# A change to a kernel

A Trainium2 kernel in raw Bass. Each change is traced through the code before it is run; then its result is given, and at the end why.

## The inputs

From the reference program:

~~~python
D_MODEL = 1024
BATCH = 1
SEQ = 1024
DEPTH = 1
HEAD_DIM = 64
N_ATT_HEADS = 6
N_KV_GROUPS = 2
ATT_WIDTH = N_ATT_HEADS * HEAD_DIM
KV_WIDTH = N_KV_GROUPS * HEAD_DIM
N_IDX_HEADS = 8
IDX_DIM = 32
TOPK_MAX = 256
Q_BLOCK = 128
CONV_CHANNELS = 384
SHORT_CONV_K = 3
N_CROSS_HEADS = 4
CROSS_WIDTH = N_CROSS_HEADS * HEAD_DIM
MEM_LEN = 256
N_BRANCHES = 3
D_FF = 2816
FFN_CONV_K = 3
ROPE_THETA = 500000.0
ROPE_FRACTION = 4
NORM_EPS = 1e-6
PROJ_SIZES = (ATT_WIDTH, KV_WIDTH, KV_WIDTH, N_IDX_HEADS * IDX_DIM, IDX_DIM, N_IDX_HEADS,
              3 * CONV_CHANNELS, CROSS_WIDTH, N_BRANCHES * D_MODEL)
PROJ_WIDTH = sum(PROJ_SIZES)
N_MIXERS = 2
N_MEM = 256
MEM_HEADS = 4
MEM_HD = 64
SB_HEADS = 12
SB_HD = 64
SB_BLOCK = 128
HG_HEADS = 6
HG_DK = 128
HG_DV = 128
HG_CHUNK = 64
D_FF_2 = 4 * D_MODEL
D_MIX = SB_HEADS * SB_HD + MEM_HEADS * MEM_HD
SB_PROJ = 3 * SB_HEADS * SB_HD + MEM_HEADS * MEM_HD
N_LAYERS_A = (DEPTH + N_MIXERS - 1) // N_MIXERS
LN_EPS = 1e-5
def setup_inputs(seed=0):
    out = dict(first_inputs(seed))
    for name, value in second_inputs(seed + 1).items():
        if name != "x":
            out[name + "_2"] = value
    return out
def setup_inputs(seed=0):
    import zlib
    import numpy as np
    out = dict(_drawn_inputs(seed))
    spreads = {}
    factors = {'b_gate': 8.0, 'g_mem': 8.0, 'g_ffn': 4.074, 'g_final': 2.702, 'ln_ffn_b_2': 2.782}
    for name, (base, spread) in spreads.items():
        noise = np.random.default_rng([zlib.crc32(name.encode()), seed]).standard_normal(out[name].shape)
        drawn = base * np.exp(spread * noise) if base else spread * noise
        out[name] = __import__('jax').numpy.asarray(drawn.astype(out[name].dtype))
    for name, factor in factors.items():
        out[name] = (out[name] * factor).astype(out[name].dtype)
    return out
~~~

## The kernel

This version passes the check below. Parts that the changes do not touch are left out, as marked.

~~~python
from contextlib import ExitStack
import numpy as np
import concourse.bass as bass
from concourse import mybir
F32 = mybir.dt.float32
F32R = mybir.dt.float32r
ACT = mybir.ActivationFunctionType
ALU = mybir.AluOpType
AX = mybir.AxisListType
P = 128
S = 1024
D = 1024
KB = D // P
TB = S // P
MEM = 256
HD = 64
ATT_H, GROUPS = 6, 2
IDX_H, IDX_D = 8, 32
TOPK = 256
# ... lines 20 to 26 left out
SCALE = HD ** -0.5
IDX_SCALE = (IDX_H * IDX_D) ** -0.5
NEG = -1e30
TAKEN = -3e38
# ... lines 31 to 42 left out
T_FF = T_WO + KB
FULL, REST = FB // FG, FB % FG
# ... lines 45 to 54 left out
FF_USES = 2 * FG + KB
U_KV2 = T_FF + FULL * FF_USES
# ... lines 57 to 63 left out
for _name, _n in (("g_mix", KB), ("g_mem", KB), ("g_ffn", KB), ("g_final", KB), ("ln1_g", KB),
                  ("ln1_b", KB), ("ln2_g", KB), ("ln2_b", KB), ("b_gate", 3 * KB), ("taps_short", 9),
                  ("pick_wi", IDX_H), ("taps_ff", 6 * FB)):
    SMALL[_name] = _at
# ... lines 68 to 75 stand in the diff
HEAD_STEPS = 12
PAIR_STEPS = 2 * HEAD_STEPS
STICK_STEPS = SB_H * HEAD_STEPS
TURN_LAG, PV_LAG = 6, 8
STRIPS = 7
# ... lines 81 to 87 left out
    for _n in range(24):
# ... lines 89 to 98 left out
def score_at(i):
    return P * (i * (i + 1) // 2)
# ... lines 101 to 104 left out
def build(nc, io, out):
    with ExitStack() as ctx:
        base = (nc.sbuf_base + 31) // 32 * 32
        def at(name, shape, dtype, kib):
            return nc.alloc_sbuf_tensor_at(name, shape, dtype, offset=base + int(kib * 1024))
        def sem(name):
            return ctx.enter_context(nc.semaphore(name))
        def pair(name):
            return [sem(f"{name}{s}") for s in range(2)]
# ... lines 114 to 118 left out
        T = at("T", [P, 4, S], F32, 88)
        mats = {name: at(name, [P, P], F32, 104 + 0.5 * n) for n, name in enumerate(MATRICES)}
        ident, ones = mats["ident"], mats["ones"]
# ... lines 122 to 125 left out
        Y0 = 112
        k_f = at("k_f", [P, S], F32, Y0)
        q_f = at("q_f", [P, 3, S], F32, Y0 + 4)
        v_f = at("v_f", [P, TB, P], F32, Y0 + 16)
        score = at("score", [P, score_at(TB)], F32, Y0 + 20)
# ... lines 131 to 145 left out
        qi_hi, qi_lo = (at(n, [P, 2, IDX_S], F32R, 88 + 6 * m) for m, n in enumerate(("qi_hi", "qi_lo")))
        ki_hi, ki_lo = (at(n, [P, S], F32R, Y0 + 98 + 4 * m) for m, n in enumerate(("ki_hi", "ki_lo")))
        stack_in = at("stack_in", [P, 4 * STACK], F32, Y0 + 36)
        stack_mats = at("stack_mats", [P, 4, STACK], F32R, Y0 + 106)
        ki_stack = at("ki_stack", [P, S], F32R, Y0 + 46)
        qi_stack = at("qi_stack", [P, IDX_H, IDX_S], F32R, Y0 + 50)
        yc_hi = at("yc_hi", [P, 3, S], F32R, Y0 + 74)
# ... lines 153 to 161 stand in the diff
        qc2_f = at("qc2_f", [P, 2, S], F32, Y0 + 38)
        y2_f = at("y2_f", [P, KB, S], F32, Y0 + 38)
        qs_hi, qs_lo, ks = (at(n, [P, 3, S], F32R, Y0 + 12 * m) for m, n in enumerate(("qs_hi", "qs_lo", "ks")))
# ... lines 165 to 169 left out
        out_low = at("out_low", [HD, 2, 512], F32, Y0 + 104)
        stay = [at(f"stay{n}", [P, 512], F32, kib) for n, kib in enumerate((96, 98, 100, 102, 107, Y0 + 36, Y0 + 108))]
# ... lines 172 to 175 left out
        row_max, neg_max = tiny[:, 0:8], tiny[:, 8:16]
        row_sum, inv_sum = tiny[:, 16:24], tiny[:, 24:32]
# ... lines 178 to 181 left out
        dense = ctx.enter_context(nc.psum_tensor("dense", [P, 2, S], F32))
        side = ctx.enter_context(nc.psum_tensor("side", [P, 2, S], F32))
        weights_loaded = [sem(f"weights_loaded{r}") for r in range(RAW)]
        weights_rounded, weights_split = sem("weights_rounded"), sem("weights_split")
        tile_done, first_done = sem("tile_done"), sem("first_of_two_done")
        sums_free = pair("sums_free")
        consts_in, tables_in, x_back, out_stored = sem("consts_in"), sem("tables_in"), sem("x_back"), sem("out_stored")
        x_loaded = [sem(f"x_loaded{c}") for c in range(4)]
        mem_loaded, mem2_loaded = sem("mem_loaded"), sem("mem2_loaded")
        met = {e: sem(f"met_{e}") for e in ("pe", "act", "dve")}
        squares, squares_used = sem("squares_ready"), sem("squares_used")
        sum_ready, own_ready = sem("sum_ready"), sem("own_sums_ready")
        std_ready, diag_ready, spread_ready = sem("std_ready"), sem("diagonals_ready"), sem("spread_ready")
        scaled, shifted = sem("scaled_ready"), sem("shifted_ready")
        centred = sem("centred_ready")
        parts = {n: (sem(n + "_rounded"), sem(n + "_split")) for n in (
            "h", "mem", "ym", "yc", "ya", "merged", "h2", "hidden", "x2", "mem2", "y2", "x3", "hidden2")}
        yc_ready = sem("conv_out_ready")
        turned, roped, turn_free = sem("proj_turned"), sem("proj_rotated"), pair("turn_free")
        idx_round, idx_split, stacked, stack_copied = (sem("index_rounded"), sem("index_split"), sem("index_stacked"),
                                                       sem("index_stack_copied"))
        idx_ready, rel_ready, rel_used = sem("index_products"), sem("relu_ready"), sem("relu_used")
# ... lines 204 to 209 stand in the diff
        att_sums, att_free, merged_sum = sem("att_out_ready"), pair("att_out_free"), sem("merged_ready")
        tap_ready, taps_done, acted = sem("first_tap_ready"), sem("taps_done"), sem("hidden_gate_ready")
        product_ready, squared = sem("hidden_product_ready"), sem("hidden_squared")
        v_copied, v_turned, v_rounded, v_split = (sem("stick_values_copied"), sem("stick_values_turned"),
                                                  sem("stick_values_rounded"), sem("stick_values_split"))
        half_done = sem("stick_half_done")
        q_rounded, q_split, k_rounded, k_split = (sem("stick_q_rounded"), sem("stick_q_split"), sem("stick_k_rounded"),
                                                  sem("stick_k_split"))
        z_ready, stay_ready, scanned, w_ready = (sem("z_ready"), sem("stay_ready"), sem("stay_scanned"),
                                                 sem("stick_weights_ready"))
        w_turned, w_round, w_split = sem("stick_weights_turned"), sem("stick_weights_rounded"), sem("stick_weights_split")
        pv_done, low_ready, y_copied = sem("stick_pv_done"), sem("stick_low_parts_ready"), sem("stick_heads_copied")
        x_spilled, x_returned = sem("x_spilled"), [sem(f"x_returned{n}") for n in range(2)]
        spill_gate = nc.dram_tensor("spill_gate", [KB, P, S], F32).ap()
# ... lines 224 to 229 stand in the diff
            return side[:, 0, 512 * (m % 2) + c0:512 * (m % 2) + 512]
        def z_bank(n):
            return side[:, 1, 512 * (n % 2):512 * (n % 2) + chunk(n)[5]]
        def project_bank(p, c, half):
            return dense[:, 1 if p == 0 and c == 1 else 0, 512 * half:512 * half + 512]
# ... lines 235 to 242 left out
        def meet(eng, me, count):
            count[0] += 1
            eng.drain().then_inc(met[me], 1)
            for other in met:
                if other != me:
                    eng.wait_ge(met[other], count[0])
# ... lines 249 to 273 left out
        def _(pool):
            def split(t, r, loads):
                pool.wait_ge(weights_loaded[r], loads)
                pool.tensor_tensor(w_hi[:, r % 2, :], raw[:, r, :], zero[:, 0:1].broadcast_to([P, D]), ALU.add).then_inc(weights_rounded, 1)
# ... lines 278 to 281 left out
            pool.drain()
# ... lines 283 to 298 left out
            def split_part(t, part):
# ... lines 300 to 311 left out
                done = pool.tensor_tensor(w_lo[:, t % 2, half], raw[:, t % RAW, half], w_hi[:, t % 2, half].bitcast(F32),
                                          ALU.subtract)
                if part == 3:
                    done.then_inc(weights_split, 1)
            def stick_steps():
                for n in range(STICK_STEPS):
                    w, width = weights_of(n), chunk(n)[5]
                    pool.wait_ge(scanned, n + 1)
                    pool.tensor_tensor(w[:, 0:width - 1], w[:, 0:width - 1], stay[n % STRIPS][:, 1:width], ALU.mult
                                       ).then_inc(w_ready, 1)
                    if n in SPLIT_W:
# ... lines 323 to 333 stand in the diff
                pool.tensor_tensor(w_lo[:, t % 2, :], raw[:, t % RAW, :], w_hi[:, t % 2, :].bitcast(F32), ALU.subtract
                                   ).then_inc(weights_split, 1)
            split_tiles(T_KV2 + 4, T_SB + 3)
# ... lines 337 to 339 left out
        def _(pe):
            met_n, norm_n = [0], {"sq": 0, "mean": 0, "diag": 0}
# ... lines 342 to 358 left out
            def tile(t, u, hi=a_hi, lo=a_lo, blocks=KB, width=S, at_block=0, ready=None, i=0, per=(0, 0),
# ... lines 360 to 364 left out
                product(t % 2, halves(dense, s, width), hi, lo, blocks, at_block, ready).then_inc(done, 1)
# ... lines 366 to 482 left out
            def probs_turn(n, n0, blocks):
                pe.wait_ge(lg_p, n0 + n + 1)
                if n >= 2:
                    pe.wait_ge(lg_oc, n0 + n - 1)
                for b in range(blocks):
                    last = pe.transpose(dense[:, n % 2, b * P:b * P + P], T[:, n % 2, b * P:b * P + P], ident[:, :])
                last.then_inc(lg_t, 1)
            def memory(u_kv, qc, n0):
                emptied(pe, u_kv + 2)
                emptied(pe, u_kv + 3)
                for mt in range(2):
                    for j in range(2):
                        last = pe.transpose(side[:, 0, mt * MEM + j * P:mt * MEM + j * P + P],
                                            vm_t[:, j, mt * P:mt * P + P], ident[:, :])
                last.then_inc(mturned, 1)
                meet(pe, "pe", met_n)
                for n in range(TB + 2):
                    if n < TB:
                        if n >= 2:
                            pe.wait_ge(lg_exp, n0 + n - 1)
                        for h in range(4):
                            o = 512 * (h % 2) + MEM * (h // 2)
                            r = slice(HD * (h % 2), HD * (h % 2) + HD)
                            last = pe.matmul(side[:, n % 2, o:o + MEM], qc[r, h // 2, n * P:n * P + P], km_f[r, h // 2, :],
                                             start=h < 2, stop=True, skip_group_check=True)
                        last.then_inc(lg_ready, 1)
                    if 1 <= n <= TB:
                        probs_turn(n - 1, n0, KB)
                    if n >= 2:
                        b = n - 2
                        pe.wait_ge(lg_tc, n0 + b + 1)
                        for h in range(4):
                            q = 2 * (h % 2) + h // 2
                            for mt in range(2):
                                last = pe.matmul(dense[:, b % 2, h * P:h * P + P], vm_f[:, mt, h // 2 * P:h // 2 * P + P],
                                                 T[:, 2 + b % 2, (2 * q + mt) * P:(2 * q + mt) * P + P],
                                                 start=h == 0 and mt == 0, stop=mt == 1, skip_group_check=True)
                        last.then_inc(lg_o, 1)
                meet(pe, "pe", met_n)
# ... lines 522 to 524 left out
            def gate_blocks(i):
                for j in range(2):
                    for c in range(4):
# ... lines 528 to 530 left out
                        else:
                            if isinstance(i, int) and j == 0:
                                pe.wait_ge(parts["yc"][1], 3)
                                pe.wait_ge(parts["ym"][1], 2)
                            tile(t, t, hi=yc_hi, lo=yc_lo, blocks=3, i=i, per=(8, 8), done=first_done)
                            if not isinstance(i, int):
                                pe.wait_ge(branch_free[j], i)
# ... lines 538 to 564 stand in the diff
                t = T_ATT + n
                tile(t, t, hi=ya_hi, lo=ya_lo, blocks=3, done=first_done)
                if n >= 2:
                    pe.wait_ge(att_free[n % 2], n // 2)
                product(t % 2, halves(side, n % 2), ya_hi, ya_lo, 3, at_block=3).then_inc(tile_done, 1)
            for n in range(KB):
                if n == 0:
                    two_tiles(T_WO, T_WO, parts["merged"][1], lag=4)
# ... lines 573 to 603 left out
            h2 = parts["h2"][1]
            hidden = parts["hidden"][1]
            repeat(pe, FULL, feed(T_FF, T_FF, 2 * FG, hidden, FG, (FF_TILES, FF_USES), h2, 0))
            for n in range(4):
                tile(T_KV2 + n, U_KV2 + n, hi=m_hi, lo=m_lo, width=MEM, ready=parts["mem2"][1] if n == 0 else None)
            feed(T_REST, U_REST, 2 * REST, hidden, REST, (0, 0), None, FULL * FG)(0, behind=squares_part)
            rms(S, begin=KB - 2)
# ... lines 611 to 617 stand in the diff
                    if half == 0:
                        pe.wait_ge(weights_split, t + 1)
                    if c == 0 and p:
                        pe.wait_ge(v_split, 2 * p - 1 + half)
# ... lines 622 to 625 left out
                o, x = project_bank(p, c, half), slice(512 * half, 512 * half + 512)
# ... lines 627 to 663 left out
            def values(u):
                head, kind, b = u // HEAD_STEPS, u % HEAD_STEPS // 4, 3 - u % 4
                c0, kb = P * b if kind < 2 else 0, b + 4 * (kind == 1)
                first = u % 4 == 0 and kind < 2
# ... lines 668 to 712 left out
        def _(act):
            met_n, norm_n = [0], {"used": 0, "own": 0, "scaled": 0}
# ... lines 715 to 755 left out
            def memory_copy(t, u, n, qc):
                act.wait_ge(tile_done, t + 1)
                dst, width = (km_f[:, n, :], MEM) if n < 2 else (vm_t[:, n - 2, :], MEM) if n < 4 else (qc[:, n - 4, :], S)
                act.activation(dst, dense[:, u % 2, 0:width], ACT.Copy).then_inc(sums_free[u % 2], 1)
            act.activation(ki_hi[:, :], ki_f[:, :], ACT.Copy).then_inc(idx_round, 1)
            for t in range(2):
                act.activation(qi_hi[:, t, :], qi_f[:, t, TOPK:S], ACT.Copy).then_inc(idx_round, 1)
            for n in range(IDX_H + 1):
                act.wait_ge(stacked, n + 1)
                act.activation(ki_stack[0:STACK, :] if n == 0 else qi_stack[0:STACK, n - 1, :],
                               side[0:STACK, n % 2, 0:S if n == 0 else IDX_S], ACT.Copy).then_inc(stack_copied, 1)
            for n in range(IDX_STEPS):
# ... lines 768 to 771 left out
                act.activation(T[:, n % 2, 0:P * (i + 1)], side[:, n % 2, 0:P * (i + 1)], ACT.Relu).then_inc(rel_ready, 1)
# ... lines 773 to 775 left out
            def memory(yf, y0, n0):
                meet(act, "act", met_n)
                for n in range(TB + 2):
                    if n < TB:
                        act.wait_ge(lg_max, n0 + n + 1)
                        if n >= 2:
                            act.wait_ge(lg_t, n0 + n - 1)
                        for q in range(4):
                            e = 4 * (n % 2) + q
                            last = act.activation(T[:, n % 2, q * MEM:q * MEM + MEM], side[:, n % 2, q * MEM:q * MEM + MEM],
                                                  ACT.Exp, bias=neg_max[:, e:e + 1], scale=SCALE,
                                                  accum_out=row_sum[:, e:e + 1])
                        last.then_inc(lg_exp, 1)
                    if 1 <= n <= TB:
                        copy_turned(n - 1, n0, S)
                    if n >= 2:
                        b = n - 2
                        act.wait_ge(lg_o, n0 + b + 1)
                        heads = dense[:, b % 2, 0:512].rearrange("p (j e q) -> p j e q", j=2, e=2)
                        for e in range(2):
                            r = slice(HD * e, HD * e + HD)
                            last = act.activation(yf[r, y0:y0 + 2, b * P:b * P + P], heads[r, :, e, :], ACT.Copy)
                        last.then_inc(lg_oc, 1)
            def copy_turned(n, n0, width):
                act.wait_ge(lg_t, n0 + n + 1)
                if n >= 2:
                    act.wait_ge(lg_o, n0 + n - 1)
                act.activation(T[:, 2 + n % 2, 0:width], dense[:, n % 2, 0:width], ACT.Copy).then_inc(lg_tc, 1)
            memory(ym_f, 0, 0)
            act.drain()
# ... lines 806 to 811 stand in the diff
                if j:
                    act.wait_ge(conv_used, j)
                act.activation(T[:, 0, :], dense[:, t % 2, :], ACT.Copy).then_inc(sums_free[t % 2], 1)
                act.wait_ge(yc_ready, j + 1)
                act.activation(yc_hi[:, j, :], T[:, 2, :], ACT.Copy).then_inc(parts["yc"][0], 1)
            def gate_blocks(i):
                first = isinstance(i, int)
                for j in range(2):
                    t = T_GATE + 4 * j
                    for c in range(3):
                        b = SMALL["b_gate"] + 3 * j + c
                        act.activation(bias_now[:, :], small[:, b:b + 1] if first else small[:, bass.ds(i * 6 + b, 1)], ACT.Copy)
                        act.drain()
# ... lines 825 to 832 left out
                        act.drain()
                        if c == 0:
                            act.dma_start(spill_gate[bass.ds(i * 2 + j, 1)].rearrange("a p s -> p (a s)")
                                          if not first else spill_gate[j], T[:, j, :]).then_inc(gate_spilled[j], 16)
                    act.wait_ge(part_ready, i * 2 + (j + 1))
                    act.dma_start(spill_part[bass.ds(i * 2 + j, 1)].rearrange("a p s -> p (a s)")
                                  if not first else spill_part[j], gates[:, 2 * j, :]).then_inc(part_spilled[j], 16)
# ... lines 840 to 843 left out
            meet(act, "act", met_n)
            def fetch(j):
                act.dma_start(back[:, 2 * (j % 2), :], spill_gate[j]).then_inc(fetched[j % 2], 16)
# ... lines 847 to 871 stand in the diff
                    fetch(j + 2)
                act.activation(a_hi[:, j, :], T[:, j % 2, :], ACT.Copy).then_inc(parts["merged"][0], 1)
                if j in (KB // 2 - 2, KB - 2):
                    half = slice(0, KB // 2) if j < KB // 2 else slice(KB // 2, KB)
# ... lines 876 to 880 left out
            act.activation(m_hi[:, :, :], m_in[:, :, :], ACT.Copy).then_inc(parts["mem2"][0], 1)
            def gated(i, t0, n_f, f0, per):
                cols = SMALL["taps_ff"] + 6 * f0
                act.drain()
                act.activation(taps_act[:, 0:6 * n_f], small[:, bass.ds(i * (6 * FG) + cols, 6 * n_f)]
                               if not isinstance(i, int) else small[:, cols:cols + 6 * n_f], ACT.Copy)
                act.drain()
                for f in range(n_f):
                    for c in range(2):
# ... lines 890 to 893 left out
                        if f >= 2 or not isinstance(i, int) or f0:
                            act.wait_ge(parts["hidden"][1] if c == 0 else product_ready, i * FG + (f0 + f - 1))
                        act.activation(T[:, slot, :], dense[:, u % 2, :], ACT.Copy,
                                       scale=taps_act[:, 6 * f + 3 * c + 2:6 * f + 3 * c + 3]).then_inc(tap_ready, 1)
# ... lines 898 to 900 left out
                    act.activation(b_hi[:, f, :], T[:, 2 * (f % 2), :], ACT.Copy).then_inc(parts["hidden"][0], 1)
            gu = [T_FF]
            repeat(act, FULL, lambda i: gated(i, T_FF, FG, 0, FF_TILES))
            for n in range(5):
                if n < 4:
# ... lines 906 to 909 left out
                    act.activation(w_hi[:, t % 2, :], raw[:, t % RAW, :], ACT.Copy).then_inc(weights_rounded, 1)
                if n:
                    memory_copy(T_KV2 + n - 1, U_KV2 + n - 1, n - 1, None)
# ... lines 913 to 915 left out
            root(TB, EPS_RMS)
            round_scaled(a_hi, lambda k: x_res[:, k, :], "x2")
            for n in range(2):
# ... lines 919 to 925 stand in the diff
                src, x = project_bank(p, 0, half), slice(512 * half, 512 * half + 512)
                if half:
                    act.wait_ge(tile_done, T_SB + 3 * p + 1)
                else:
                    act.wait_ge(half_done, 3 * p + 1)
                for e in range(2):
                    if 2 * p + e >= 3:
                        act.wait_ge(z_ready, HEAD_STEPS * (2 * p + e - 2))
                    for d in range(2):
                        last = act.activation(qs_hi[HD * d:HD * d + HD, (2 * p + e) % 3, x], src[HD * e:HD * e + HD, :], ACT.Copy,
                                              scale=SCALE)
# ... lines 937 to 947 left out
            def copy_values(p, half):
# ... lines 949 to 952 left out
                act.activation(sv_t[:, 512 * half:512 * half + 512], project_bank(p, 2, half), ACT.Copy).then_inc(v_copied, 1)
# ... lines 954 to 1021 left out
        def _(dve):
            met_n, norm_n = [0], {"sum": 0, "std": 0, "shift": 0}
# ... lines 1024 to 1085 left out
            dve.tensor_tensor(ki_lo[:, :], ki_f[:, :], ki_hi[:, :].bitcast(F32), ALU.subtract).then_inc(idx_split, 1)
# ... lines 1087 to 1091 left out
            for n in range(IDX_STEPS):
                i, h = TOPK // P + n // IDX_H, n % IDX_H
                w = P * (i + 1)
                sc = score[:, score_at(i):score_at(i) + w]
                dve.wait_ge(rel_ready, n + 1)
                if h == 0:
                    dve.tensor_scalar(sc, T[:, n % 2, 0:w], wi_f[:, i, h:h + 1], None, ALU.mult).then_inc(rel_used, 1)
                else:
                    dve.drain()
                    dve.scalar_tensor_tensor(sc, T[:, n % 2, 0:w], wi_f[:, i, h:h + 1], sc, ALU.mult, ALU.add
                                             ).then_inc(rel_used, 1)
            dve.drain()
# ... lines 1104 to 1106 left out
            dve.drain()
            def topk_round():
                for i in range(TOPK // P, TB):
                    dve.max(best[:, i - TOPK // P, :], score[:, score_at(i):score_at(i + 1)])
                dve.drain()
                for i in range(TOPK // P, TB):
                    sc = score[:, score_at(i):score_at(i + 1)]
                    dve.match_replace(sc, best[:, i - TOPK // P, :], sc, TAKEN)
                dve.drain()
            def memory(n0, layer):
                dve.wait_ge(mturned, layer + 1)
                dve.tensor_copy(vm_f[:, :, :], side[:, 0, 0:512].rearrange("p (m d) -> p m d", m=2))
                meet(dve, "dve", met_n)
                for n in range(TB):
                    e = 4 * (n % 2)
                    dve.wait_ge(lg_ready, n0 + n + 1)
                    dve.tensor_reduce(row_max[:, e:e + 4], side[:, n % 2, :].rearrange("p (q m) -> p q m", q=4), AX.X,
                                      ALU.max)
                    dve.drain()
                    dve.tensor_scalar(neg_max[:, e:e + 4], row_max[:, e:e + 4], -SCALE, None, ALU.mult
                                      ).then_inc(lg_max, 1)
                    dve.wait_ge(lg_exp, n0 + n + 1)
                    dve.reciprocal(inv_sum[:, e:e + 4], row_sum[:, e:e + 4])
                    dve.drain()
                    for q in range(4):
                        pq = T[:, n % 2, q * MEM:q * MEM + MEM]
                        last = dve.tensor_scalar(pq, pq, inv_sum[:, e + q:e + q + 1], None, ALU.mult)
                    last.then_inc(lg_p, 1)
            memory(0, 0)
# ... lines 1136 to 1141 stand in the diff
                    topk_round()
                emptied(dve, t)
                dve.wait_ge(tile_done, t + 2)
                dve.tensor_tensor(T[:, 1, :], dense[:, (t + 1) % 2, :], T[:, 0, :], ALU.mult
                                  ).then_inc(sums_free[(t + 1) % 2], 1)
                dve.drain().then_inc(conv_used, 1)
                dve.tensor_scalar(T[:, 2, :], T[:, 1, :], par("taps_short", 3 * j + 2), None, ALU.mult)
                for d in (1, 2):
                    dve.drain()
                    dve.scalar_tensor_tensor(T[:, 2, d:S], T[:, 1, 0:S - d], par("taps_short", 3 * j + 2 - d), T[:, 2, d:S],
                                             ALU.mult, ALU.add)
                dve.drain()
# ... lines 1154 to 1156 left out
                dve.drain().then_inc(yc_ready, 1)
                low((yc_hi[:, j, :], yc_lo[:, j, :]), j, T[:, 2, :], "yc", j + 1)
            def gate_blocks(i):
                for j in range(2):
# ... lines 1161 to 1166 left out
                    dve.wait_ge(first_done, i * 2 + (j + 1))
                    dve.tensor_tensor(g1, dense[:, (t + 3) % 2, :], g1, ALU.mult).then_inc(sums_free[(t + 3) % 2], 1)
                    dve.wait_ge(tile_done, i * 8 + (t + 4))
                    dve.tensor_tensor(g2, side[:, j, :], g2, ALU.mult).then_inc(branch_free[j], 1)
# ... lines 1171 to 1195 stand in the diff
                    t, m = T_ATT + j // 2, j // 2
                    src = dense[:, t % 2, :] if j % 2 == 0 else side[:, m % 2, :]
                    if j >= 2:
                        dve.wait_ge(parts["merged"][1], j - 1)
# ... lines 1200 to 1206 left out
                    dve.drain()
# ... lines 1208 to 1222 left out
            dve.wait_ge(parts["mem2"][0], 1)
            for k in range(KB):
                dve.tensor_tensor(m_lo[:, k, :], m_in[:, k, :], m_hi[:, k, :].bitcast(F32), ALU.subtract
                                  ).then_inc(parts["mem2"][1], 1)
# ... lines 1227 to 1235 left out
            def gated(i, t0, u0, n_f, f0, per, n0):
                cols = SMALL["taps_ff"] + 6 * f0
                dve.drain()
                dve.tensor_copy(taps_dve[:, 0:6 * n_f], small[:, bass.ds(i * (6 * FG) + cols, 6 * n_f)]
                                if not isinstance(i, int) else small[:, cols:cols + 6 * n_f])
                dve.drain()
                for f in range(n_f):
                    for c in range(2):
                        u, slot = u0 + 2 * f + c, 2 * (f % 2) + c
                        dve.wait_ge(tap_ready, i * (2 * FG) + (2 * (f0 + f) + c + 1))
                        for d in (1, 2):
# ... lines 1247 to 1249 left out
                            if d == 1:
                                dve.drain()
                        last.then_inc(sums_free[u % 2], 1)
                        dve.drain().then_inc(taps_done, 1)
                    g, v = T[:, 2 * (f % 2), :], T[:, 2 * (f % 2) + 1, :]
                    dve.wait_ge(acted, i * FG + (f0 + f + 1))
                    dve.tensor_tensor(g, g, v, ALU.mult).then_inc(product_ready, 1)
                    dve.wait_ge(parts["hidden"][0], i * FG + (f0 + f + 1))
                    dve.tensor_tensor(b_lo[:, f, :], g, b_hi[:, f, :].bitcast(F32), ALU.subtract
                                      ).then_inc(parts["hidden"][1], 1)
                down(i, t0 + 2 * n_f, u0 + 2 * n_f, per, n0)
            repeat(dve, FULL, lambda i: gated(i, T_FF, T_FF, FG, 0, FF_TILES, 12))
# ... lines 1262 to 1268 stand in the diff
            dve.drain()
            def take_q(p, half):
                src, x = project_bank(p, 0, half), slice(512 * half, 512 * half + 512)
                dve.wait_ge(q_rounded, 2 * p + half + 1)
                for e in range(2):
                    r, s = slice(HD * e, HD * e + HD), (2 * p + e) % 3
                    for d in range(2):
                        last = dve.scalar_tensor_tensor(qs_lo[HD * d:HD * d + HD, s, x], src[r, :], SCALE,
                                                        qs_hi[r, s, x].bitcast(F32), ALU.mult, ALU.subtract)
# ... lines 1278 to 1304 left out
            for n in range(STICK_STEPS + PV_LAG + 1):
                e = n - PV_LAG - 1
                if e >= 0 and group_end(e) is not None:
                    head, th = group_end(e) // 2, group_end(e) % 2
                    dve.wait_ge(low_ready, group_end(e) + 1)
                    dve.tensor_tensor(y2_f[HD * (head % 2):HD * (head % 2) + HD, head // 2, 512 * th:512 * th + 512],
                                      out_bank(th)[0:HD, :], out_low[:, th, :], ALU.add).then_inc(y_copied, 1)
                if n < STICK_STEPS:
                    _, kind, _, _, _, width = chunk(n)
                    strip, before = stay[n % STRIPS], stay[(n - 4) % STRIPS]
# ... lines 1315 to 1389 left out
        at = 0
# ... lines 1391 to 1471 left out
    for n, half in ((0, 4), (2, 8)):
# ... lines 1473 to 1512 left out
~~~

## The check

Each version is built for the chip and then run in the instruction-level simulator with its race detector on. The run must end, and the outputs must be finite and agree with the reference within bounds. A version can fail by a data race, a semaphore race, a deadlock, NaN or inf, wrong values, a read of memory that it has not written, or a refusal by the build. The simulator fills memory that was never written with NaN and refuses most reads of bytes that still belong to an earlier tile.

## Change 1, to the kernel above

~~~diff
--- before.py
+++ after.py
@@ -68,8 +68,19 @@
     _at += _n
 SMALL_N = _at
 IDX_STEPS = (TB - TOPK // P) * IDX_H
-DSA_PLAN = [(i, h) for i in range(TB) for h in range(ATT_H)]
+DSA_PLAN = [(i, g) for i in range(TB) for g in range(GROUPS)]
 DSA_STEPS = len(DSA_PLAN)
+REP = ATT_H // GROUPS
+DSA_TURNS = [(s, kb) for s, (i, g) in enumerate(DSA_PLAN) for kb in range(i + 1)]
+DSA_X0 = [DSA_TURNS.index((s, 0)) for s in range(DSA_STEPS)] + [len(DSA_TURNS)]
+DSA_LEAD, DSA_LAG, DSA_STRIPS = 3, 3, 9
+def logits_at(s, j):
+    first, last = DSA_X0[s - 2] - 1, DSA_X0[s - 1] - 2
+    return first + (last - first) * j // (REP - 1)
+LOGITS_AT = {}
+for _n in range(REP * DSA_LEAD, REP * DSA_STEPS):
+    LOGITS_AT.setdefault(logits_at(_n // REP, _n % REP), []).append(_n)
+DUP_AT = {logits_at(s, 0) - 1: s for s in range(DSA_LEAD + 1, DSA_STEPS)}
 IDX_S = S - TOPK
 STACK = 3 * IDX_D
 MATRICES = ("ident", "ones", "swap_att", "swap_idx", "rep_ki", "rep_swap_ki", "causal_q", "strict_q")
@@ -153,9 +164,15 @@
         yc_lo = at("yc_lo", [P, 3, S], F32R, Y0 + 86)
         gates = at("gates", [P, 4, S], F32, Y0 + 38)
         ya_f = at("ya_f", [P, 3, S], F32, Y0 + 38)
-        ya_hi = at("ya_hi", [P, 3, S], F32R, Y0 + 50)
-        ya_lo = at("ya_lo", [P, 3, S], F32R, Y0 + 62)
-        back = at("back", [P, 4, S], F32, Y0 + 74)
+        ya_hi = at("ya_hi", [P, 3, S], F32R, Y0 + 58)
+        ya_lo = at("ya_lo", [P, 3, S], F32R, Y0 + 70)
+        back = at("back", [P, 4, S], F32, Y0 + 82)
+        k_stack = at("k_stack", [P, GROUPS, S], F32R, Y0 + 98)
+        v_stack = [at(f"v_stack{g}", [P, TB, P], F32R, Y0 + (54, 106)[g]) for g in range(GROUPS)]
+        strips = [at(f"strip{n}", [P, S], F32, 24 + 4 * n) for n in range(DSA_STRIPS)]
+        pt_hi, pt_lo = (at(n, [P, 4, REP * P], F32R, 60 + 6 * m) for m, n in enumerate(("pt_hi", "pt_lo")))
+        qd_hi, qd_lo = (at(n, [P, 4, REP, P], F32R, 72 + 6 * m) for m, n in enumerate(("qd_hi", "qd_lo")))
+        att_low = at("att_low", [HD, 2, REP * P], F32, 84)
         x_res = at("x_res", [P, KB, S], F32, Y0)
         b_hi = at("b_hi", [P, FG, S], F32R, Y0 + 38)
         b_lo = at("b_lo", [P, FG, S], F32R, Y0 + 54)
@@ -204,6 +221,12 @@
         mturned = sem("mem_values_turned")
         lg_ready, lg_max, lg_exp, lg_p = sem("logits_ready"), sem("row_max_ready"), sem("exp_ready"), sem("probs_ready")
         lg_t, lg_tc, lg_o, lg_oc = (sem("probs_turned"), sem("probs_copied"), sem("heads_ready"), sem("heads_copied"))
+        kv_round, kv_split, picked, masked = sem("kv_rounded"), sem("kv_split"), sem("keys_picked"), sem("masks_ready")
+        dup_round, dup_split = sem("queries_rounded"), sem("queries_split")
+        d_ready, d_max, d_exp, d_inv, d_probs = (sem("att_logits_ready"), sem("att_row_max_ready"), sem("att_exp_ready"),
+                                                 sem("att_inverse_ready"), sem("att_probs_ready"))
+        d_turned, d_round, d_split = sem("att_probs_turned"), sem("att_probs_rounded"), sem("att_probs_split")
+        d_out, d_low, d_copied = sem("att_values_done"), sem("att_low_parts_ready"), sem("att_heads_copied")
         conv_used = sem("conv_gate_used")
         part_ready, branch_free = sem("partial_ready"), pair("branch_free")
         gate_spilled, part_spilled, fetched = pair("gate_spilled"), pair("partial_spilled"), pair("fetched")
@@ -224,6 +247,12 @@
         spill_x = nc.dram_tensor("spill_x", [P, KB, S], F32).ap()
         spill_part = nc.dram_tensor("spill_part", [KB, P, S], F32).ap()
         block = ctx.enter_context(nc.Block())
+        def att_turn_bank(x):
+            return dense[:, 0, 512 * (x % 2):512 * (x % 2) + REP * P]
+        def att_out_bank(s):
+            return dense[:, 1, 512 * (s % 2):512 * (s % 2) + REP * P]
+        def group_rows(g):
+            return slice(HD * g, HD * g + HD)
         def out_bank(kind, c0=0):
             return dense[:, 1, 512 * (kind > 0) + c0:512 * (kind > 0) + 512]
         def turn_bank(m, c0=0):
@@ -323,11 +352,25 @@
                         t, part = SPLIT_W[n]
                         split_part(T_SB + t, part)
             split_tiles(RAW, T_ATT + 2)
-            for i in range(TB):
+            pool.wait_ge(picked, 1)
+            for i in range(TOPK // P, TB):
+                sc = score[:, score_at(i):score_at(i + 1)]
+                pool.tensor_scalar(sc, sc, TAKEN / 2, NEG, ALU.is_gt, ALU.mult).then_inc(masked, 1)
+            def att_low_part(i):
                 cols = slice(i * P, i * P + P)
                 pool.wait_ge(parts["ya"][0], i + 1)
                 pool.tensor_tensor(ya_lo[:, :, cols], ya_f[:, :, cols], ya_hi[:, :, cols].bitcast(F32), ALU.subtract
                                    ).then_inc(parts["ya"][1], 1)
+            for n in range(REP * DSA_STEPS):
+                s, e = n // REP, n % 8
+                w = P * (DSA_PLAN[s][0] + 1)
+                pool.wait_ge(d_inv, n + 1)
+                pool.tensor_scalar(strips[n % DSA_STRIPS][:, 0:w], strips[n % DSA_STRIPS][:, 0:w], inv_sum[:, e:e + 1], None,
+                                   ALU.mult).then_inc(d_probs, 1)
+                if n % (GROUPS * REP) == GROUPS * REP - 1 and s >= 2 * GROUPS:
+                    att_low_part(s // GROUPS - 2)
+            for i in range(TB - 2, TB):
+                att_low_part(i)
             split_tiles(T_ATT + 2, T_KV2)
             for t in range(T_KV2, T_KV2 + 4):
                 pool.wait_ge(weights_rounded, t + 1)
@@ -538,27 +581,46 @@
                             product(t % 2, halves(side, j), ym_hi, ym_lo, 2, at_block=3).then_inc(tile_done, 1)
             repeat(pe, 4, gate_blocks)
             meet(pe, "pe", met_n)
-            for n in range(DSA_STEPS + 2):
-                if n < DSA_STEPS:
-                    i, h = DSA_PLAN[n]
-                    r = slice(HD * (h // 3), HD * (h // 3) + HD)
-                    if n >= 2:
-                        pe.wait_ge(lg_max, TB + n - 1)
-                    for c in range(0, P * (i + 1), 512):
-                        e = min(P * (i + 1), c + 512)
-                        last = pe.matmul(side[:, n % 2, c:e], q_f[r, h % 3, i * P:i * P + P], k_f[r, c:e], start=True,
-                                         stop=True)
-                    last.then_inc(lg_ready, 1)
-                if 1 <= n <= DSA_STEPS:
-                    probs_turn(n - 1, TB, DSA_PLAN[n - 1][0] + 1)
+            pe.wait_ge(kv_split, 2 * GROUPS)
+            def att_logits(n):
+                s, j = n // REP, n % REP
+                i, g = DSA_PLAN[s]
+                pe.wait_ge(dup_split, s + 1)
                 if n >= 2:
-                    b = n - 2
-                    i = DSA_PLAN[b][0]
-                    pe.wait_ge(lg_tc, TB + b + 1)
-                    for kb in range(i + 1):
-                        last = pe.matmul(dense[:, b % 2, 0:P], v_f[:, kb, :], T[:, 2 + b % 2, kb * P:kb * P + P],
-                                         start=kb == 0, stop=kb == i)
-                    last.then_inc(lg_o, 1)
+                    pe.wait_ge(d_max, n - 1)
+                for c in range(0, P * (i + 1), 512):
+                    e = min(P * (i + 1), c + 512)
+                    pe.matmul(side[:, n % 2, c:e], qd_hi[:, s % 4, j, :], k_stack[:, g, c:e], start=True, stop=False)
+                    last = pe.matmul(side[:, n % 2, c:e], qd_lo[:, s % 4, j, :], k_stack[:, g, c:e], start=False, stop=True)
+                last.then_inc(d_ready, 1)
+            def att_turn(x):
+                s, kb = DSA_TURNS[x]
+                if kb == 0:
+                    pe.wait_ge(d_probs, REP * (s + 1))
+                if x >= 2:
+                    pe.wait_ge(d_split, x - 1)
+                for j in range(REP):
+                    last = pe.transpose(att_turn_bank(x)[:, j * P:j * P + P],
+                                        strips[(REP * s + j) % DSA_STRIPS][:, kb * P:kb * P + P], ident[:, :])
+                last.then_inc(d_turned, 1)
+            def att_values(x):
+                s, kb = DSA_TURNS[x]
+                i, g = DSA_PLAN[s]
+                if kb == 0 and s >= 2:
+                    pe.wait_ge(d_copied, s - 1)
+                pe.wait_ge(d_split, x + 1)
+                pe.matmul(att_out_bank(s), v_stack[g][:, kb, :], pt_hi[:, x % 4, :], start=kb == 0, stop=False)
+                pe.matmul(att_out_bank(s), v_stack[g][:, kb, :], pt_lo[:, x % 4, :], start=False, stop=kb == i
+                          ).then_inc(d_out, 1)
+            for n in range(REP * DSA_LEAD):
+                att_logits(n)
+            for x in range(len(DSA_TURNS) + DSA_LAG):
+                if x < len(DSA_TURNS):
+                    att_turn(x)
+                for n in LOGITS_AT.get(x, ()):
+                    att_logits(n)
+                if x >= DSA_LAG:
+                    att_values(x - DSA_LAG)
             meet(pe, "pe", met_n)
             pe.wait_ge(parts["ya"][1], TB)
             for n in range(KB // 2):
@@ -611,7 +673,7 @@
             two_tiles(T_MEM2, U_MEM2, parts["x2"][1])
             emptied(pe, U_MEM2)
             emptied(pe, U_MEM2 + 1)
-            memory(U_KV2, qc2_f, TB + DSA_STEPS)
+            memory(U_KV2, qc2_f, TB)
             def project(p, c, half, begin, end):
                 t = T_SB + 3 * p + c
                 if begin == 0:
@@ -806,6 +868,10 @@
             for k in range(2):
                 act.activation(ym_hi[:, k, :], ym_f[:, k, :], ACT.Copy).then_inc(parts["ym"][0], 1)
             meet(act, "act", met_n)
+            for g in range(GROUPS):
+                act.activation(k_stack[group_rows(g), g, :], k_f[group_rows(g), :], ACT.Copy).then_inc(kv_round, 1)
+            for g in range(GROUPS):
+                act.activation(v_stack[g][:, :, 0:HD], v_f[:, :, HD * g:HD * g + HD], ACT.Copy).then_inc(kv_round, 1)
             for j in range(3):
                 t = T_CONV + 3 * j
                 act.wait_ge(tile_done, t + 1)
@@ -847,25 +913,47 @@
                 act.dma_start(back[:, 2 * (j % 2) + 1, :], spill_part[j]).then_inc(fetched[j % 2], 16)
             fetch(0)
             fetch(1)
+            def att_high(i):
+                act.wait_ge(d_copied, GROUPS * (i + 1))
+                act.activation(ya_hi[:, :, i * P:i * P + P], ya_f[:, :, i * P:i * P + P], ACT.Copy).then_inc(parts["ya"][0], 1)
+            def round_queries(s):
+                i, g = DSA_PLAN[s]
+                if s >= 4:
+                    act.wait_ge(d_ready, REP * (s - 3))
+                for half in (g, 1 - g):
+                    last = act.activation(qd_hi[group_rows(half), s % 4, :, :], q_f[group_rows(g), :, i * P:i * P + P], ACT.Copy)
+                last.then_inc(dup_round, 1)
+            def exponentials(n):
+                w, e = P * (DSA_PLAN[n // REP][0] + 1), n % 8
+                act.wait_ge(d_max, n + 1)
+                act.activation(strips[n % DSA_STRIPS][:, 0:w], strips[n % DSA_STRIPS][:, 0:w], ACT.Exp, bias=neg_max[:, e:e + 1],
+                               scale=SCALE, accum_out=row_sum[:, e:e + 1]).then_inc(d_exp, 1)
+            for s in range(DSA_LEAD + 1):
+                round_queries(s)
+            for n in range(REP * DSA_LEAD):
+                exponentials(n)
+            for x in range(len(DSA_TURNS) + DSA_LAG + 1):
+                if x < len(DSA_TURNS):
+                    act.wait_ge(d_turned, x + 1)
+                    if x >= 4:
+                        act.wait_ge(d_out, x - 3)
+                    act.activation(pt_hi[:, x % 4, :], att_turn_bank(x), ACT.Copy).then_inc(d_round, 1)
+                for n in LOGITS_AT.get(x - 1, ()):
+                    exponentials(n)
+                if x in DUP_AT:
+                    round_queries(DUP_AT[x])
+                e = x - DSA_LAG - 1
+                if e >= 0 and e + 1 in DSA_X0:
+                    s = DSA_X0.index(e + 1) - 1
+                    act.wait_ge(d_out, e + 1)
+                    if s >= 2:
+                        act.wait_ge(d_copied, s - 1)
+                    act.activation(att_low[:, s % 2, :], att_out_bank(s)[HD:P, :], ACT.Copy).then_inc(d_low, 1)
+                    if s % GROUPS == 1 and s > 1:
+                        att_high(s // GROUPS - 1)
+            att_high(TB - 1)
+            meet(act, "act", met_n)
             act.dma_start(m_in[:, :, :], io["mem2_t"]).then_inc(mem2_loaded, 16)
-            for n in range(DSA_STEPS + 2):
-                if n < DSA_STEPS:
-                    w, e = P * (DSA_PLAN[n][0] + 1), n % 8
-                    act.wait_ge(lg_max, TB + n + 1)
-                    act.activation(T[:, n % 2, 0:w], T[:, n % 2, 0:w], ACT.Exp, bias=neg_max[:, e:e + 1], scale=SCALE,
-                                   accum_out=row_sum[:, e:e + 1]).then_inc(lg_exp, 1)
-                if 1 <= n <= DSA_STEPS:
-                    copy_turned(n - 1, TB, P * (DSA_PLAN[n - 1][0] + 1))
-                if n >= 2:
-                    i, h = DSA_PLAN[n - 2]
-                    r = slice(HD * (h // 3), HD * (h // 3) + HD)
-                    act.wait_ge(lg_o, TB + n - 1)
-                    act.activation(ya_f[r, h % 3, i * P:i * P + P], dense[r, n % 2, 0:P], ACT.Copy).then_inc(lg_oc, 1)
-                    if h == ATT_H - 1:
-                        act.wait_ge(lg_oc, TB + n - 1)
-                        act.activation(ya_hi[:, :, i * P:i * P + P], ya_f[:, :, i * P:i * P + P], ACT.Copy
-                                       ).then_inc(parts["ya"][0], 1)
-            meet(act, "act", met_n)
             for j in range(KB):
                 act.wait_ge(merged_sum, j + 1)
                 if j + 2 < KB:
@@ -919,7 +1007,7 @@
                 memory_copy(T_MEM2 + n, U_MEM2 + n, 4 + n, qc2_f)
             act.wait_ge(parts["x2"][1], KB)
             act.dma_start(spill_x, x_res[:, :, :]).then_inc(x_spilled, 16)
-            memory(y2_f, 6, TB + DSA_STEPS)
+            memory(y2_f, 6, TB)
             act.wait_ge(x_spilled, 16)
             meet(act, "act", met_n)
             def take_q(p, half):
@@ -1136,6 +1224,14 @@
             for k in range(2):
                 low((ym_hi[:, k, :], ym_lo[:, k, :]), k, ym_f[:, k, :], "ym", k + 1)
             meet(dve, "dve", met_n)
+            for g in range(GROUPS):
+                dve.wait_ge(kv_round, g + 1)
+                dve.tensor_tensor(k_stack[group_rows(1 - g), g, :], k_f[group_rows(g), :],
+                                  k_stack[group_rows(g), g, :].bitcast(F32), ALU.subtract).then_inc(kv_split, 1)
+            for g in range(GROUPS):
+                dve.wait_ge(kv_round, GROUPS + g + 1)
+                dve.tensor_tensor(v_stack[g][:, :, HD:P], v_f[:, :, HD * g:HD * g + HD], v_stack[g][:, :, 0:HD].bitcast(F32),
+                                  ALU.subtract).then_inc(kv_split, 1)
             for j in range(3):
                 t = T_CONV + 3 * j
                 with dve.Fori(0, 3 if j == 2 else 2):
@@ -1171,25 +1267,61 @@
                     dve.drain()
                     dve.tensor_tensor(g1, g1, g2, ALU.add).then_inc(part_ready, 1)
             repeat(dve, 4, gate_blocks)
-            sc = score[:, score_at(2):score_at(TB)]
-            dve.tensor_scalar(sc, sc, TAKEN / 2, NEG, ALU.is_gt, ALU.mult)
+            dve.drain().then_inc(picked, 1)
             meet(dve, "dve", met_n)
-            for n in range(DSA_STEPS):
-                i, e = DSA_PLAN[n][0], n % 8
+            def split_queries(s):
+                i, g = DSA_PLAN[s]
+                dve.wait_ge(dup_round, s + 1)
+                for half in (g, 1 - g):
+                    last = dve.tensor_tensor(qd_lo[group_rows(half), s % 4, :, :], q_f[group_rows(g), :, i * P:i * P + P],
+                                             qd_hi[group_rows(g), s % 4, :, :].bitcast(F32), ALU.subtract)
+                last.then_inc(dup_split, 1)
+            def mask(n):
+                s, e = n // REP, n % 8
+                i = DSA_PLAN[s][0]
                 w = P * (i + 1)
-                dve.wait_ge(lg_ready, TB + n + 1)
-                if n >= 2:
-                    dve.wait_ge(lg_t, TB + n - 1)
-                dve.tensor_tensor_reduce(out=T[:, n % 2, 0:w], in0=side[:, n % 2, 0:w],
+                dve.wait_ge(d_ready, n + 1)
+                if i >= TOPK // P:
+                    dve.wait_ge(masked, i - TOPK // P + 1)
+                if s >= 3:
+                    dve.wait_ge(d_turned, DSA_X0[s - 2])
+                dve.tensor_tensor_reduce(out=strips[n % DSA_STRIPS][:, 0:w], in0=side[:, n % 2, 0:w],
                                          in1=score[:, score_at(i):score_at(i) + w], scale=1.0, scalar=TAKEN, op0=ALU.add,
                                          op1=ALU.max, accum_out=row_max[:, e:e + 1])
                 dve.drain()
-                dve.tensor_scalar(neg_max[:, e:e + 1], row_max[:, e:e + 1], -SCALE, None, ALU.mult).then_inc(lg_max, 1)
-                dve.wait_ge(lg_exp, TB + n + 1)
-                dve.reciprocal(inv_sum[:, e:e + 1], row_sum[:, e:e + 1])
-                dve.drain()
-                dve.tensor_scalar(T[:, n % 2, 0:w], T[:, n % 2, 0:w], inv_sum[:, e:e + 1], None, ALU.mult
-                                  ).then_inc(lg_p, 1)
+                dve.tensor_scalar(neg_max[:, e:e + 1], row_max[:, e:e + 1], -SCALE, None, ALU.mult).then_inc(d_max, 1)
+            def inverse(n):
+                e = n % 8
+                dve.wait_ge(d_exp, n + 1)
+                if n >= 8:
+                    dve.wait_ge(d_probs, n - 7)
+                dve.reciprocal(inv_sum[:, e:e + 1], row_sum[:, e:e + 1]).then_inc(d_inv, 1)
+            for s in range(DSA_LEAD + 1):
+                split_queries(s)
+            for n in range(REP * DSA_LEAD + 2):
+                if n < REP * DSA_LEAD:
+                    mask(n)
+                if n >= 2:
+                    inverse(n - 2)
+            for x in range(len(DSA_TURNS) + DSA_LAG + 1):
+                if x < len(DSA_TURNS):
+                    dve.wait_ge(d_round, x + 1)
+                    dve.tensor_tensor(pt_lo[:, x % 4, :], att_turn_bank(x), pt_hi[:, x % 4, :].bitcast(F32), ALU.subtract
+                                      ).then_inc(d_split, 1)
+                for n in LOGITS_AT.get(x, ()):
+                    mask(n)
+                for n in LOGITS_AT.get(x - 2, ()):
+                    inverse(n)
+                if x in DUP_AT:
+                    split_queries(DUP_AT[x])
+                e = x - DSA_LAG - 1
+                if e >= 0 and e + 1 in DSA_X0:
+                    s = DSA_X0.index(e + 1) - 1
+                    i, g = DSA_PLAN[s]
+                    dve.wait_ge(d_low, s + 1)
+                    dve.tensor_tensor(ya_f[group_rows(g), :, i * P:i * P + P],
+                                      att_out_bank(s)[0:HD, :].rearrange("p (j q) -> p j q", j=REP),
+                                      att_low[:, s % 2, :].rearrange("p (j q) -> p j q", j=REP), ALU.add).then_inc(d_copied, 1)
             meet(dve, "dve", met_n)
             for j in range(KB + 1):
                 if j < KB:
@@ -1262,7 +1394,7 @@
             gated(0, T_REST, U_REST, REST, FULL * FG, 0, 12 + FULL * KB // 2)
             inverse_std(TB)
             scale_all(lambda k: x_res[:, k, :], lambda k: x_res[:, k, :], "g_final", "x2", a_hi, a_lo, S)
-            memory(TB + DSA_STEPS, 1)
+            memory(TB, 1)
             meet(dve, "dve", met_n)
             for n, name in enumerate(("ident", "strict_q")):
                 dve.tensor_copy(stick_mats[:, n, :], mats[name][:, :])
~~~

### Trace

**Step 1. Hunks in order.**
- Module constants: `DSA_PLAN` becomes 16 (block, group) steps. Adds `DSA_TURNS`, `DSA_X0`, `LOGITS_AT`, `DUP_AT`.
- SBUF: `ya_hi`, `ya_lo`, `back` move. New are `k_stack`, `v_stack`, nine `strips`, `pt_hi/lo`, `qd_hi/lo`, `att_low`.
- Seventeen semaphores. `att_turn_bank` is dense banks 0–1, `att_out_bank` dense banks 2–3.
- Pool: masks the score, scales the strips, makes `ya_lo`.
- PE: stacked logits into `side`, transposes, value products; second `memory` gets base `TB`.
- ACT: rounds k, v, queries and probabilities; exponentials; low part; `m_in` load later.
- DVE: splits, masking, reciprocals, final add; second `memory` gets base `TB`.

**Step 2. Schedule tables.** Block i has i+1 turns for each group, so `DSA_X0` = 0,1,2,4,6,9,12,16,20,25,30,36,42,49,56,64,72. `logits_at` gives s=3: 0,0,0; s=4: 1,1,2; s=5: 3,3,4; s=6: 5,6,7; s=8: 11,12,14; s=15: 48,51,54. `DUP_AT` keys are 0,2,4,7,10,14,18,23,28,34,40,47, all distinct, covering s=4..15. Logits 9..47 each appear once, after the prologue's 0..8.

**Step 3. Space.** Strips fill 24..60 KiB (9 × 4). `pt_hi` is 4·384·4 = 6144 B, 60..66; `pt_lo` 66..72; `qd_hi` 72..78; `qd_lo` 78..84; `att_low` 84..87; T starts at 88. Above Y0: score ends at 20 + 4608·4 B = 38; `ya_f` 38..50; `v_stack0` 54..58; `ya_hi` 58..70; `ya_lo` 70..82; `back` 82..98; `k_stack` 98..106; `v_stack1` 106..110. That end equals the old `stay` end (Y0+108 plus 2 KiB), so the top does not grow. The new buffers do not overlap each other.

**Step 4. Do early writes hit live bytes?** `k_stack` and `v_stack` are written before conv and gates. They cover `ki_hi/lo` (98..106), `stack_mats` (106) and part of `qi_stack` (50..74), all index operands. Those reads precede the `meet` calls around `memory`. `gates` ends exactly at 54, and `yc_lo` ends at 98. The homes of `ym_hi/lo`, `m_in`, `a_hi` and the small tables are in left-out lines; nothing printed conflicts. Strips and queries are written only after the post-gate `meet`, where PE has finished the gate tiles. `fetch` into `back` over `yc` also follows that `meet`.

**Step 5. Is the arithmetic unchanged?** `k_stack` plane g holds the rounded k in rows g and the remainder in rows 1-g; `qd_hi` and `qd_lo` repeat the query part in both halves. The two matmuls give (q_hi+q_lo)(k_hi+k_lo). `v_stack` makes output rows 0:64 the high product and 64:128 the low; both `pt` parts accumulate. DVE adds one PSUM operand to `att_low`, both at partition 0, into `group_rows(g)`; j matches the old `h % 3`. The mask `is_gt TAKEN/2, mult NEG` is the old expression per block for i=2..7. Every row of each new operand is written. Both SBUF inputs in the splits start on the same rows, so the Trainium skill's warning about inputs in different quadrants does not arise.

**Step 6. Strips and tiny columns.** Could `mask(n)` overwrite a strip that is still being transposed? Strip n%9 was last used by step s-3, and `dve.wait_ge(d_turned, DSA_X0[s - 2])` counts all its turns: s=3 waits 1, s=15 waits 49. Column e=n%8: `inverse(n)` runs two iterations after `mask(n)`; n=9 inverts at x=2, while `mask(17)` is at x=4. `inverse(n)` waits `d_exp`, so `neg_max` and `row_sum` were consumed. `inv_sum` reuse waits `d_probs, n - 7`. In the prologue, `mask(8)` follows `inverse(5)`.

**Step 7. PSUM.** `side[:, n % 2]` is rewritten after `d_max, n - 1`, meaning `mask(n-2)` finished. The turn bank x%2 waits `d_split, x - 1`; DVE's read waits `d_round`, so ACT and DVE never read it together, which the Trainium skill makes a collision even for two reads. The out bank s%2 waits `d_copied, s - 1`; ACT's low read waits `d_out, e + 1`, DVE waits `d_low`. Each logits chunk starts its own bank, and each step's value group starts its bank once at kb=0, with no other open group there.

**Step 8. Four-slot rings.** `pt_hi[x % 4]` waits `d_out, x - 3`, so values(x-4) completed; `pt_lo` follows through `d_round`. `round_queries(s)` waits `d_ready, REP * (s - 3)`, all logits of s-4, and the DVE write follows `dup_round`. `att_low` slot s%2 waits `d_copied, s - 1`.

**Step 9. First trips, for deadlock.** The prologue needs `dup_split` 1..3, `d_max`, `d_exp`; `inverse(8)` needs `d_probs` 1, which Pool reaches after `picked`. At x=0 PE turns, then logits 9,10,11; the last waits for `mask(9)`, which DVE runs at x=0 after `d_round` 1. At x=1 logits 12 needs `dup_split` 5, from `DUP_AT[0]`. At x=4 the turn needs `d_probs` 12, whose `inverse(11)` is at DVE x=2. At x=5 values(2) needs `d_copied` 1, copied at x=4 after `d_out` 1 from PE x=3. No cycle appears.

**Step 10. Middle and end.** Turn X0[s] needs `inverse(3s+2)`, done at DVE iteration X0[s-1], with its exponential at ACT X0[s-1]-1. Can Pool block inside `att_low_part`? After n=17 it has already raised `d_probs` to 18 and waits for `att_high(0)` at ACT x=9; turn 9 is s=5 and needs exactly 18. For s=2m+1, DVE up to x=X0[2m]+3 inverts at most n=6m+8, needing 6m+1 against 6m+6 available. The tail has e=71 giving s=15, then `att_high(7)` waits 16 and Pool supplies parts 6 and 7.

**Step 11. Removed waits and counts.** The old loop advanced all eight `lg_*` semaphores by `DSA_STEPS`; all three engines now pass `TB` to the second `memory`, matching the eight increments of the first. The meets per engine are unchanged. `parts["ya"]` still ends at 8. The `m_in` load now follows the closing `meet`. Pool has no meet, but PE's waits on `d_probs` and `parts["ya"][1]` cover its accesses.

**Step 12. Forecast.** No fault follows from the printed lines. The riskiest access is the strip rewrite by `mask`, closed by the `d_turned` wait; the relocated buffers over unseen allocations are the residual risk. A pass is expected.

Verdict before the run: it passes the check (chance of passing: 83 in 100).

### Result

The version passed the check. It also gave the right result on a Trainium2 chip.

## Why change 1 passed

A near version deadlocked:

~~~text
DeadlockException: Deadlock detected!
simulate(): machine quiescent with 17 timeline(s) still parked — deadlock:
  core 0 I-11749: parked on SemWait { wait: SyncWait { sync_type: semaphore, id: 189, ant_name: Some("att_probs_turned"), wait_mode: sem_ge_imm, wait_value: Some(7), wait_reg: None }, receive_overhead_ns: 4 }
  core 0 I-14925: parked on SemWait { wait: SyncWait { sync_type: semaphore, id: 184, ant_name: Some("att_logits_ready"), wait_mode: sem_ge_imm, wait_value: Some(19), wait_reg: None }, receive_overhead_ns: 11 }
[cut]
~~~

From that version to this one:

~~~diff
--- before.py
+++ after.py
@@ -76,5 +76,5 @@
 DSA_LEAD, DSA_LAG, DSA_STRIPS = 3, 3, 9
 def logits_at(s, j):
-    first, last = DSA_X0[s - 2] - 1, DSA_X0[s] - (3 if s < 7 else 4)
+    first, last = DSA_X0[s - 2] - 1, DSA_X0[s - 1] - 2
     return first + (last - first) * j // (REP - 1)
 LOGITS_AT = {}
~~~

The change could most easily have broken in the order of logits. `d_ready` and `d_max` are plain counts, so they need logits issued as 0, 1, 2, and so on. `last = DSA_X0[s - 1] - 2` ends step s one slot before step s+1 begins at `DSA_X0[s - 1] - 1`: step 5 falls at 3, 3, 4 and step 6 at 5, 6, 7.

In the near version, step 5 fell at 3, 4, 6 and step 6 at 5, 7, 9, so logits 18 (x=5) came before logits 17 (x=6). PE's logits 18 raised `d_ready` to 18 only. DVE's `mask(18)` waits for 19, which is the message's `att_logits_ready` 19. At x=5 DVE runs its masks before its inverses, so `inverse(14)` stood behind that mask. PE's `att_turn(6)` needs `d_probs` 15, which needs `inverse(14)`, and it precedes logits 17 in PE's order. ACT's x=6 trip waits for turn 6, the message's `att_probs_turned` 7. The instruction ids are not tied to lines in print, but both waits match the code.

The deciding rule comes from the code: each engine issues in program order, and a count stands for a particular n only while n ascends.

The trace in hindsight. Steps 2, 9 and 10 decided it: step 2's recounted slots ascend, and step 10 places the last inverse of step s at `DSA_X0[s-1]`, before turn `DSA_X0[s]`. The trace never states that the counts need ascending n, and step 12 names the strip rewrite as riskiest, not this order.

One side remark is false. Step 6 says of `d_exp` "`neg_max` and `row_sum` were consumed"; `row_sum` is written by that exponential and read afterwards by `reciprocal`. Its column timing still holds.

Steps 3 and 4 leaned on left-out allocations and last uses. The simulator's pass and the right result on the chip settle those doubts for these runs.

To carry over. When a change spreads numbered work over slots by a formula and several engines track it with counting semaphores, check that the last slot of each group does not come after the first slot of the next, since an inverted pair can make a count wait for work queued behind it.
